# A change to a kernel

A Trainium2 kernel in raw Bass for eight cores. Each change is traced through the code before it is run; then its result is given, and at the end why.

## The inputs

From the reference program:

~~~python
D_MODEL = 1024
BATCH = 2
SEQ = 8192
DEPTH = 1
MEM_LEN = 256
CONV_CH = 512
CONV_WIDTH = 31
N_HEADS = 8
N_KV_HEADS = 2
HEAD_DIM = 64
GQ = N_HEADS // N_KV_HEADS
ATTN_W = N_HEADS * HEAD_DIM
KV_W = N_KV_HEADS * HEAD_DIM
WINDOW = 128
BLOCK = 128
D_MIX = CONV_CH + ATTN_W
D_IN = 2 * CONV_CH + ATTN_W + 2 * KV_W
MEM_HEADS = 4
MEM_HEAD_DIM = D_MODEL // MEM_HEADS
N_GROUPS = 4
EXPERTS_PER_GROUP = 4
N_EXPERTS = N_GROUPS * EXPERTS_PER_GROUP
TOP_K = 2
D_EXPERT = D_MODEL // 2
ALPHA = (2.0 * DEPTH) ** 0.25
BETA = (8.0 * DEPTH) ** -0.25
LN_EPS = 1e-5
kernel_name = 'hybrid_conformer_swa_sink_memory_hmoe'
def setup_inputs(seed: int = 0) -> dict:
    key = jax.random.key(seed)
    ks = jax.random.split(key, 26)
    L = DEPTH
    def nrm(k, shape, scale):
        return jax.random.normal(k, shape, jnp.float32) * scale
    return {
        'x': nrm(ks[0], (BATCH, SEQ, D_MODEL), 1.0),
        'mem': nrm(ks[1], (BATCH, MEM_LEN, D_MODEL), 1.0),
        'w_in': nrm(ks[2], (L, D_MODEL, D_IN), D_MODEL ** -0.5),
        'b_in': nrm(ks[3], (L, D_IN), 0.01),
        'w_dw': nrm(ks[4], (L, CONV_WIDTH, CONV_CH), CONV_WIDTH ** -0.5),
        'b_dw': nrm(ks[5], (L, CONV_CH), 0.01),
        'g_conv_norm': 1.0 + nrm(ks[6], (L, CONV_CH), 0.02),
        'b_conv_norm': nrm(ks[7], (L, CONV_CH), 0.01),
        'attn_sinks': nrm(ks[8], (L, N_HEADS), 0.5),
        'w_out': nrm(ks[9], (L, D_MIX, D_MODEL), BETA * D_MIX ** -0.5),
        'g_ln1': 1.0 + nrm(ks[10], (L, D_MODEL), 0.02),
        'b_ln1': nrm(ks[11], (L, D_MODEL), 0.01),
        'w_mq': nrm(ks[12], (L, D_MODEL, D_MODEL), D_MODEL ** -0.5),
        'w_mkv': nrm(ks[13], (L, D_MODEL, 2 * D_MODEL), D_MODEL ** -0.5),
        'w_mo': nrm(ks[14], (L, D_MODEL, D_MODEL), BETA * D_MODEL ** -0.5),
        'g_ln2': 1.0 + nrm(ks[15], (L, D_MODEL), 0.02),
        'b_ln2': nrm(ks[16], (L, D_MODEL), 0.01),
        'w_group': nrm(ks[17], (L, D_MODEL, N_GROUPS), D_MODEL ** -0.5),
        'b_group': nrm(ks[18], (L, N_GROUPS), 0.01),
        'w_router': nrm(ks[19], (L, N_GROUPS, D_MODEL, EXPERTS_PER_GROUP), D_MODEL ** -0.5),
        'b_router': nrm(ks[20], (L, N_GROUPS, EXPERTS_PER_GROUP), 0.01),
        'w_gate': nrm(ks[21], (L, N_EXPERTS, D_MODEL, D_EXPERT), D_MODEL ** -0.5),
        'w_up': nrm(ks[22], (L, N_EXPERTS, D_MODEL, D_EXPERT), D_MODEL ** -0.5),
        'w_down': nrm(ks[23], (L, N_EXPERTS, D_EXPERT, D_MODEL), BETA * D_EXPERT ** -0.5),
        'g_ln3': 1.0 + nrm(ks[24], (L, D_MODEL), 0.02),
        'b_ln3': nrm(ks[25], (L, D_MODEL), 0.01),
    }
~~~

## The kernel

This version passes the check below. Parts that the changes do not touch are left out, as marked.

~~~python
import numpy as np
from contextlib import ExitStack
import concourse.bass as bass
import concourse.mybir as mybir
from concourse.bass_utils import run_bass_kernel_spmd
F32, BF16 = mybir.dt.float32, mybir.dt.bfloat16
I32, U8, F16 = mybir.dt.int32, mybir.dt.uint8, mybir.dt.float16
ds = bass.ds
AF = mybir.ActivationFunctionType
ALU = mybir.AluOpType
AX = mybir.AxisListType
NCORES = 8
D = 1024
SEQ = 8192
TOK = 2048
NG = 4
GT = 512
HALO = 128
XW = HALO + TOK
ALPHA = 2.0 ** 0.25
EPS = 1e-5
NEG = -30000.0
NSEM = 100
# ... lines 24 to 29 stand in the diff
        self.ap = ap
        self.w = None
        self.r = {}
        self.dsem = None
        self.dcnt = 0
        self.name = name
class Eng:
    def __init__(self, name, sem):
        self.name = name
        self.sem = sem
        self.count = 0
        self.observed = {}
        self.ops = []
class Sched:
    def __init__(self, nc, stack):
# ... lines 45 to 48 left out
        self.engs = {}
        for n in ("pe", "act", "dve", "pool", "sp"):
            self.engs[n] = Eng(n, self.newsem("e_" + n))
        self.pending_dma = {}
        pool = list(self.sem_pool)
        with self.nc.Block() as block:
            @block.sync
            def _(h):
# ... lines 57 to 61 left out
    def _collect(self, e, reads, writes):
        deps = {}
        def add(tok, raw):
            if tok is None:
                return
            sem, val = tok
            if sem is e.sem:
                if e.name == "pe":
                    return
            k = sem.name if hasattr(sem, "name") else id(sem)
            k = id(sem)
            if e.observed.get(k, 0) >= val:
                return
            if k not in deps or deps[k][1] < val:
                deps[k] = (sem, val)
        for t in reads:
            add(t.w, True)
        for t in writes:
            add(t.w, False)
            for tok in t.r.values():
                add(tok, False)
        waits = list(deps.values())
        for sem, val in waits:
            e.observed[id(sem)] = val
        return waits
    def op(self, eng, fn, reads=(), writes=(), inc=True, attach=True):
        e = self.engs[eng]
        waits = self._collect(e, reads, writes)
        if inc:
            e.count += 1
            tok = (e.sem, e.count)
        else:
            tok = (e.sem, e.count + 1)
        for t in reads:
            t.r[id(e.sem)] = tok
        for t in writes:
            t.w = tok
            t.r = {}
        esem = e.sem
        can_attach = attach and eng in ("act", "dve", "pool")
        def emit(h):
            ws = list(waits)
            last = ws.pop() if (ws and can_attach) else None
            for sem, val in ws:
                h.wait_ge(sem, val)
            ins = fn(h)
            if last is not None:
                ins._wait_ge(last[0], last[1])
            if inc:
                ins.then_inc(esem, 1)
        e.ops.append(emit)
    def dma(self, queue, out_ap, in_ap, reads=(), writes=(), sem_tile=None, track=True, after=(),
            **kw):
# ... lines 115 to 121 stand in the diff
        st.dcnt += 1
        tok = (st.dsem, 16 * st.dcnt)
        for t in reads:
            t.r[id(st.dsem)] = tok
# ... lines 126 to 128 left out
        if track:
            self.pending_dma[id(st.dsem)] = tok
        dsem = st.dsem
        def emit(h):
            for sem, val in waits:
                h.wait_ge(sem, val)
            fn(h).then_inc(dsem, 16)
        e.ops.append(emit)
    def wait_all_dma(self, eng="sp"):
# ... lines 138 to 140 left out
        def emit(h):
            for sem, val in toks:
                h.wait_ge(sem, val)
        e.ops.append(emit)
    def flush(self):
        self.wait_all_dma("sp")
# ... lines 147 to 155 left out
def build_program():
# ... lines 157 to 159 left out
        return dt(name, list(shape), dtype, kind="ExternalInput").ap()
# ... lines 161 to 177 left out
    wexp = din("wexp", [16, 128, 12288])
# ... lines 179 to 183 left out
    x2b = dt("x2b", [TOK, D], BF16, kind="Internal").ap()
# ... lines 185 to 187 left out
    with ExitStack() as stack:
        S = Sched(nc, stack)
        ec = stack.enter_context
        def sb(name, shape, dtype, st=None):
            return (st or stack).enter_context(nc.sbuf_tensor(name, list(shape), dtype))
# ... lines 193 to 222 left out
        cst_t, dw_t, rc_t = T(name="consts"), T(name="dw"), T(name="rc")
# ... lines 224 to 226 left out
        for dst, src, t_ in plist:
            S.dma("sp", dst[:], src, writes=[], sem_tile=t_)
        for t_ in (par_t, dw_t, rc_t):
            t_.w = (t_.dsem, 16 * t_.dcnt)
        sinkexp = sb("sinkexp", [128, 4], F32)
        sinkexp_t = T(name="sinkexp")
        S.op("act", lambda h: h.activation(out=sinkexp[:], in_=par_sinks[:], func=AF.Exp),
# ... lines 234 to 250 stand in the diff
                          :, p * 4096:(p + 1) * 4096],
                      wexp[e, :, p * 4096:(p + 1) * 4096], after=after, writes=[], sem_tile=t_, track=False,
# ... lines 253 to 267 stand in the diff
        def colsl(c):
            return slice(c * 128, (c + 1) * 128)
        def layernorm(z_ap, z_t, nch, ones_ap, outs, tmp, ntok=GT, post=None):
            for c in range(nch):
                ln_pre(z_ap, z_t, c, tmp, ntok)
            ln_post(z_ap, z_t, nch, ones_ap, outs, tmp, ntok, post)
        def ln_pre(z_ap, z_t, c, tmp, ntok=GT, cast_eng="dve"):
            zb, zb_t, z2b, z2b_t = tmp[0:4]
            if cast_eng == "act":
                S.op("act", lambda h, c=c: h.activation(out=zb[:, c, :ntok], in_=z_ap(c), func=AF.Copy),
# ... lines 278 to 327 left out
            tt_ = sb(pfx + "tt", [128, 2, GT], F32, st)
            return (zb, [T() for _ in range(nch)], z2b, [T() for _ in range(nch)], rstd, T(), nmr, nmr_t,
                    msq, msq_t, tt_, [T() for _ in range(2)])
        with ExitStack() as st:
# ... lines 332 to 361 left out
            yc_t = [T() for _ in range(4)]
# ... lines 363 to 370 left out
            def load_kv(n):
                S.dma("pool", wkv[n % 2][:], w_mkv[:, n * 512:(n + 1) * 512].rearrange("(c p) m -> p c m", p=128),
                      writes=[wkv_t[n % 2]], sem_tile=wkv_t[n % 2])
            def mem_kv(n):
                w = wkv[n % 2]
                if n < 2:
                    for c in range(4):
                        pb, pb_t = bank()
# ... lines 379 to 384 left out
                else:
                    for mc in range(2):
                        pb, pb_t = bank()
# ... lines 388 to 397 left out
            def load_x(gi):
                src = xT[:, HALO + gi * GT: HALO + (gi + 1) * GT]
                S.dma("pool", xb[gi % 2][:, :, :], src.rearrange("(c p) t -> p c t", p=128), writes=[xb_t[gi % 2]],
                      sem_tile=xb_t[gi % 2])
            def load_win(n):
                S.dma("pool", win[:, :, n * 256:(n + 1) * 256],
                      w_in[:, n * 256:(n + 1) * 256].rearrange("(c p) m -> p c m", p=128), writes=[win_t[n]],
                      sem_tile=win_t[n])
# ... lines 406 to 451 left out
            S.dma("pool", xh[:], xT[:, 0:HALO].rearrange("(c p) t -> p c t", p=128), writes=[xh_t], sem_tile=xh_t)
            for n in (4, 5):
                load_win(n)
            S.dma("pool", cst[:], consts, writes=[cst_t], sem_tile=cst_t)
            S.dma("pool", msk[:], masks, writes=[msk_t], sem_tile=msk_t)
            build_diag(0)
            build_diag(1)
            for gi in range(NG):
# ... lines 460 to 471 left out
                if gi + 1 < NG:
                    load_x(gi + 1)
                if gi == 0:
                    S.dma("pool", memb[:], memT.rearrange("(c p) t -> p c t", p=128), writes=[memb_t],
                          sem_tile=memb_t)
                    load_kv(0)
                if gi < 3:
                    load_kv(gi + 1)
                else:
# ... lines 481 to 487 stand in the diff
                        build_diag(2 + j)
                kv(xb[buf], xb_t[buf], GT, 128, 1, kb_t, vb_t)
                for j in range(4):
                    pq, pq_t = bank()
                    proj((8 + j) * 128, xb[buf], xb_t[buf], 0, GT, pq, pq_t)
# ... lines 493 to 495 left out
                if gi == 0:
                    halo()
                g = gi
                gc = slice(g * GT, (g + 1) * GT)
                def conv_chunk(j):
                    pc, pc_t = bank()
                    for tap in range(31):
                        mm(pc[:, :], pc_t, diag[:, j * 31 + tap, :], hbuf[:, j, 2 + tap:2 + tap + GT],
                           [diag_t[j], hh_t[j], hb_t[j]], tap == 0, tap == 30)
                    S.op("act", lambda h, j=j, pc=pc: h.activation(
# ... lines 506 to 513 stand in the diff
                              lambda c, gc=gc: ymix[:, c, gc], lambda c, g=g: ymT[c][g])], lt)
                def scores(b):
                    bp = b % 2
                    first = (g == 0 and b == 0)
                    qv = qb[:, :, b * 128:(b + 1) * 128]
# ... lines 519 to 531 left out
                def pv(b):
# ... lines 533 to 535 left out
                    pl_, pl_t = bank()
                    n = 0
                    for kv in range(2):
                        for po in range(2):
                            idx = kv * 2 + po
                            slot = b + po
# ... lines 542 to 575 left out
        with ExitStack() as st:
# ... lines 577 to 580 left out
            for q4 in range(4):
                S.dma("pool", wmq[:, :, q4 * 256:(q4 + 1) * 256],
                      w_mq[:, q4 * 256:(q4 + 1) * 256].rearrange("(c p) m -> p c m", p=128),
                      writes=[wmq_t[q4]], sem_tile=wmq_t[q4])
            for hf in range(2):
                S.dma("pool", wmo[:, :, hf * 512:(hf + 1) * 512],
                      w_mo[:, hf * 512:(hf + 1) * 512].rearrange("(c p) m -> p c m", p=128),
                      writes=[wmo_t[hf]], sem_tile=wmo_t[hf])
            NXT = 12
            xt = sb("xt", [128, NXT, D], F32, st)
            xt_l = [T() for _ in range(NXT)]
            xt_t = [T() for _ in range(NXT)]
            xt_s = [T() for _ in range(4)]
            def load_xt(g):
                for q in range(4):
                    tt = 4 * g + q
                    S.dma("sp", xt[:, tt % NXT, :], xtok[tt * 128:(tt + 1) * 128, :], writes=[xt_t[tt % NXT]],
                          sem_tile=xt_l[tt % NXT])
            load_xt(0)
            lng = sb("lng", [128, 4, D], F32, st)
            lng_t = T()
            for i in range(4):
                S.dma("sp", lng[:, i, :], lnrow[:, i * D:(i + 1) * D].to_broadcast([128, D]), writes=[],
                      sem_tile=lng_t)
            wrt = sb("wrt", [128, 8, 20], F32, st)
            S.dma("sp", wrt[:], w_rt.rearrange("p (c n) -> p c n", c=8), writes=[], sem_tile=lng_t)
# ... lines 607 to 615 stand in the diff
            qm_t = [T() for _ in range(8)]
            pmb = sb("pmb", [128, 2, 2, GT], BF16, st)
            pm_t = [[T(), T()], [T(), T()]]
            rl = sb("rl", [128, 2, GT], F32, st)
            rl_t = [T(), T()]
# ... lines 621 to 623 left out
            lnst_t = [T() for _ in range(8)]
            def skew(n, stages):
                ns = len(stages)
                for step in range(n + ns - 1):
                    for s_ in reversed(range(ns)):
                        i = step - s_
                        if 0 <= i < n:
                            stages[s_](i)
            def ln_stages(g, gi):
                lb = 2 * gi
                def s_b(q):
                    m = lnst[:, lb + q, :]
                    t_ = lnst_t[lb + q]
                    S.op("act", lambda h: h.activation(out=m[:, 15:16], in_=m[:, 14:15], func=AF.Ln),
                         reads=[t_], writes=[t_])
                    S.op("act", lambda h: h.activation(out=m[:, 16:17], in_=m[:, 15:16], func=AF.Exp, scale=-0.5),
                         reads=[t_], writes=[t_])
                    S.op("dve", lambda h: h.scalar_tensor_tensor(out=m[:, 17:18], in0=m[:, 12:13], scalar=-1.0,
                                                                 in1=m[:, 16:17], op0=ALU.mult, op1=ALU.mult),
                         reads=[t_], writes=[t_])
                def s_c(q):
                    m = lnst[:, lb + q, :]
                    i = (4 * g + q) % NXT
                    S.op("act", lambda h: h.activation(out=xt[:, i, :], in_=xt[:, i, :], func=AF.Identity,
                                                       scale=m[:, 16:17], bias=m[:, 17:18]),
                         reads=[lnst_t[lb + q], xt_t[i]], writes=[xt_t[i]])
                def s_d(q):
                    i = (4 * g + q) % NXT
                    S.op("dve", lambda h: h.tensor_tensor(out=xt[:, i, :], in0=xt[:, i, :], in1=lng[:, gi, :],
                                                          op=ALU.mult),
                         reads=[lng_t, xt_t[i]], writes=[xt_t[i]])
# ... lines 655 to 662 stand in the diff
                i = tt % NXT
                for hf in range(2):
                    pb, pb_t = bank()
                    hs = slice(hf * 512, (hf + 1) * 512)
                    for k in range(8):
                        mm(pb[:, :], pb_t, lhs(k), wt(hf)[:, k, :], [wt_t[hf]] + rd(k), k == 0, k == 7)
                    S.op("dve", lambda h, pb=pb, hs=hs: h.scalar_tensor_tensor(
                        out=xt[:, i, hs], in0=xt[:, i, hs], scalar=ALPHA, in1=pb[:, :], op0=ALU.mult, op1=ALU.add),
                        reads=[pb_t, xt_t[i]], writes=[xt_t[i]])
                m = lnst[:, lb + q, :]
                for hf in range(2):
                    S.op("dve", lambda h, hf=hf: h.bn_stats(out=m[:, 6 * hf:6 * hf + 6],
                                                            in_=xt[:, i, hf * 512:(hf + 1) * 512]),
                         reads=[xt_t[i]], writes=[lnst_t[lb + q]])
                S.op("dve", lambda h: h.bn_aggr(out=m[:, 12:14], in_=m[:, 0:12]), reads=[lnst_t[lb + q]],
# ... lines 678 to 704 stand in the diff
                    for k in range(8):
                        mm(pb[:, :], pb_t, wmq[:, k, colsl(c)], x1T[:, k, :], [wmq_t[c // 2], x1T_t], k == 0, k == 7)
                    S.op("act", lambda h, c=c, pb=pb: h.activation(out=qm[:, c, :], in_=pb[:, :], func=AF.Copy),
                         reads=[pb_t], writes=[qm_t[c]])
            def s3(g):
# ... lines 710 to 719 left out
                def pvh(hd):
                    par = hd % 2
                    pl_, pl_t = bank()
# ... lines 723 to 728 left out
                    for dc in range(2):
# ... lines 730 to 733 left out
                        S.op("dve", lambda h, po_=po_, dc=dc: h.tensor_tensor(
                            out=qm[:, 2 * hd + dc, :], in0=po_[:, :], in1=rl[:, par, :], op=ALU.mult),
# ... lines 736 to 741 left out
            def s4(g):
                def s_a(q):
                    ln_a(g, q, 4, lambda k: qm[:, k, q * 128:(q + 1) * 128],
                         lambda hf: wmo[:, :, hf * 512:(hf + 1) * 512], wmo_t, lambda k: [qm_t[k]])
# ... lines 746 to 754 stand in the diff
            def router(g):
                for q in range(4):
                    tt = 4 * g + q
                    i = tt % NXT
                    b2 = q % 2
                    for hf in range(2):
                        pb, pb_t = bank()
                        for j in range(4):
                            k = hf * 4 + j
                            S.op("pe", lambda h, pb=pb, k=k, j=j, i=i: h.transpose(
                                out=pb[:, j * 128:(j + 1) * 128], in_=xt[:, i, k * 128:(k + 1) * 128],
                                identity=idf[:]),
                                reads=[xt_t[i], par_t], writes=[pb_t], inc=(j == 3))
                        S.op("act" if hf else "dve",
# ... lines 769 to 773 left out
                             reads=[pb_t], writes=[x2T_t[b2][hf]])
                    pb, pb_t = bank()
                    for k in range(8):
                        mm(pb[:, 0:20], pb_t, x2T[:, b2, k, :], wrt[:, k, :], [x2T_t[b2][k // 4], lng_t],
                           k == 0, k == 7)
                    S.op("dve", lambda h, pb=pb, tt=tt: h.tensor_tensor(out=lg[:, tt, :], in0=pb[:, 0:20],
                                                                        in1=par_brt[:, :], op=ALU.add),
                         reads=[pb_t, rc_t], writes=[lg_t])
                    if g == 0:
                        tl = 4 * (NG - 1) + q
# ... lines 784 to 790 stand in the diff
            def run4(g):
                s_a, fin = s4(g)
                skew(4, [s_a] + ln_stages(g, 2) + [fin])
            run1(0)
            tr1(0)
# ... lines 796 to 801 stand in the diff
                    router(g - 1)
                run4(g)
# ... lines 804 to 822 stand in the diff
                S.dma("sp", lng3[:, i, :], lnrow[:, (4 + i) * D:(5 + i) * D].to_broadcast([128, D]), writes=[],
                      sem_tile=lng3_t)
            lng3_t.w = (lng3_t.dsem, 16 * lng3_t.dcnt)
            i48 = rc[:, 0:48]
# ... lines 827 to 831 left out
            ones48 = rc[:, 512:560]
            R = sb("R", [128, 16, 48], F32, st)
# ... lines 834 to 845 left out
            tr = R[:, :, 23]
# ... lines 847 to 886 left out
            QI = sb("QI", [128, 256], I32, st)
            Q_t = T()
            def qop(eng, fn, reads=(), writes=()):
                S.op(eng, fn, reads=[Q_t, rc_t] + list(reads), writes=[Q_t] + list(writes))
# ... lines 891 to 899 left out
            nbi = QI[:, 0:16]
            posi = sb("posi", [128, 32], I32, st)
            posi_t = T()
            pli = QI[:, 16:48]
            pbi = QI[:, 48:80]
            qop("dve", lambda h: h.tensor_tensor_scan(C, smask, to[:, 0:256], 0.0, op0=ALU.mult, op1=ALU.add),
                reads=[to_t])
            qop("dve", lambda h: h.tensor_tensor(out=pf, in0=C, in1=rk[:, 0:256], op=ALU.add), reads=[rk_t])
            qop("dve", lambda h: h.tensor_tensor(out=pf, in0=pf, in1=to[:, 0:256], op=ALU.subtract), reads=[to_t])
# ... lines 909 to 914 stand in the diff
            qop("dve", lambda h: h.scalar_tensor_tensor(
                out=pf.rearrange("p (e t) -> p e t", t=16), in0=bexc.unsqueeze(2).to_broadcast([128, 16, 16]),
                scalar=128.0, in1=pf.rearrange("p (e t) -> p e t", t=16), op0=ALU.mult, op1=ALU.add))
            for c in range(2):
                qop("dve", lambda h, c=c: h.tensor_tensor(out=pt2, in0=pf, in1=M12[:, c, :], op=ALU.mult),
                    reads=[R_t])
                qop("dve", lambda h, c=c: h.tensor_reduce(out=posf[:, 16 * c:16 * c + 16],
                                                          in_=pt2.rearrange("p (e t) -> p t e", t=16),
                                                          axis=AX.X, op=ALU.add))
            qop("dve", lambda h: h.tensor_copy(out=posi[:], in_=posf), writes=[posi_t])
            qop("dve", lambda h: h.tensor_scalar(pli, posi[:], 127, None, op0=ALU.bitwise_and), reads=[posi_t])
            qop("dve", lambda h: h.tensor_scalar(pbi, posi[:], 7, None, op0=ALU.arith_shift_right), reads=[posi_t])
# ... lines 927 to 931 left out
            S.op("dve", lambda h: h.tensor_tensor(out=Am[:], in0=i48.unsqueeze(1).to_broadcast([128, 32, 48]),
                                                  in1=pbf.unsqueeze(2).to_broadcast([128, 32, 48]),
                                                  op=ALU.is_equal), reads=[Q_t, rc_t], writes=[Am_t])
            S.op("dve", lambda h: h.tensor_tensor(out=Am[:], in0=Am[:],
                                                  in1=tval.unsqueeze(2).to_broadcast([128, 32, 48]),
                                                  op=ALU.mult), reads=[Am_t, rc_t], writes=[Am_t])
            S.op("dve", lambda h: h.tensor_tensor(out=Bm[:], in0=i128.unsqueeze(1).to_broadcast([128, 32, 128]),
                                                  in1=plf.unsqueeze(2).to_broadcast([128, 32, 128]),
                                                  op=ALU.is_equal), reads=[Q_t, rc_t], writes=[Bm_t])
            ix, ix_t = banks[2]
            for i in range(32):
                S.op("pe", lambda h, i=i: h.matmul(ix[:, 0:48], lhsT=Bm[:, i, :], rhs=Am[:, i, :], start=i == 0,
                                                   stop=i == 31), reads=[Am_t, Bm_t], writes=[ix_t], inc=(i == 31))
            idx = sb("idx", [128, 48], I32, st)
# ... lines 946 to 952 stand in the diff
            tab_t = T()
# ... lines 954 to 997 stand in the diff
                S.dmaf("pool", lambda h: h.indirect_dma_start(
                    out=xg[:, b % 3, :], out_offset=None, in_=x2b[:, :],
                    in_offset=bass.IndirectOffsetOnAxis(ap=idx[:, b:b + 1], axis=0)),
                    reads=[idx_t] + x2b_t, writes=[xg_t[b % 3]], sem_tile=xg_t[b % 3])
            xgT = sb("xgT", [128, 2, 8, 128], BF16, st)
            xgT_t = [T(), T()]
# ... lines 1004 to 1008 left out
            hT_t = [T(), T()]
# ... lines 1010 to 1012 left out
            Y_t = [T() for _ in range(3)]
# ... lines 1014 to 1017 left out
            def tx(b):
                pb, pb_t = banks[4]
                pv_ = pb[:, :].bitcast(BF16)
                i = b % 2
                for k in range(8):
                    S.op("pe", lambda h, k=k: h.transpose(out=pv_[:, k * 128:(k + 1) * 128],
                                                          in_=xg[:, b % 3, k * 128:(k + 1) * 128], identity=ident_b),
                         reads=[xg_t[b % 3], cst_t], writes=[pb_t], inc=(k == 7))
                S.op("act", lambda h: h.activation(out=xgT[:, i, :, :].rearrange("p a b -> p (a b)"), in_=pv_[:, :],
                                                   func=AF.Copy),
                     reads=[pb_t], writes=[xgT_t[i]])
            def gu(b, half):
                i = b % 2
                pb, pb_t = banks[2 * i + half]
# ... lines 1032 to 1038 stand in the diff
                else:
                    S.op("dve", lambda h: h.tensor_tensor(out=hx[:, i, :], in0=sgm[:, i, :], in1=pb[:, :],
                                                          op=ALU.mult),
                         reads=[sgm_t[i], pb_t], writes=[hx_t[i]])
            def ht(b):
                i = b % 2
                pb, pb_t = banks[5]
                pv_ = pb[:, :].bitcast(BF16)
                for k in range(4):
                    S.op("pe", lambda h, k=k: h.transpose(out=pv_[:, k * 128:(k + 1) * 128],
                                                          in_=hx[:, i, k * 128:(k + 1) * 128], identity=ident_b),
                         reads=[hx_t[i], cst_t], writes=[pb_t], inc=(k == 3))
                S.op("dve", lambda h: h.tensor_copy(out=hT[:, i, :], in_=pv_[:, 0:512]),
                     reads=[pb_t], writes=[hT_t[i]])
            def dn(b):
                i = b % 2
                for hf in range(2):
                    pb, pb_t = banks[6 + hf]
                    for fc in range(4):
# ... lines 1058 to 1074 stand in the diff
            tx(0)
            for b in range(NBLK + 1):
                if b < NBLK:
                    gu(b, 0)
                if b >= 1:
                    reg_w(b - 1, 16, 24)
                    ht(b - 1)
                if b < NBLK:
                    gu(b, 1)
                    if b + 1 < NBLK:
                        reg_w(b + 1, 0, 16)
                        tx(b + 1)
                        if b + 3 < NBLK:
# ... lines 1088 to 1096 stand in the diff
            zf = sb("zf", [128, NF, D], F32, st)
            zf_l = [T() for _ in range(NF)]
            zf_s = [T() for _ in range(NF)]
            zf_t = [T() for _ in range(NF)]
            fst = sb("fst", [128, NF, 20], F32, st)
            fst_t = [T() for _ in range(NF)]
            dg = sb("dg", [128, 32], F32, st)
            rop("dve", lambda h: h.tensor_reduce(out=gsum, in_=gd, axis=AX.X, op=ALU.add))
            rop("dve", lambda h: h.reciprocal(out=gp, in_=gsum))
            rop("dve", lambda h: h.tensor_tensor(out=d21, in0=m2, in1=m1, op=ALU.subtract))
            rop("act", lambda h: h.activation(out=d21, in_=d21, func=AF.Exp))
            rop("dve", lambda h: h.tensor_scalar(s1v, d21, 1.0, None, op0=ALU.add))
            rop("dve", lambda h: h.reciprocal(out=s1v, in_=s1v))
            rop("dve", lambda h: h.tensor_tensor(out=s2v, in0=d21, in1=s1v, op=ALU.mult))
            rop("dve", lambda h: h.tensor_tensor(out=s1v, in0=s1v, in1=gp, op=ALU.mult))
            rop("dve", lambda h: h.tensor_tensor(out=s2v, in0=s2v, in1=gp, op=ALU.mult))
            def f_a(t):
                i = t % NF
                S.dma("sp", zf[:, i, :], x2f[t * 128:(t + 1) * 128, :], reads=x2f_t, writes=[zf_t[i]],
                      sem_tile=zf_l[i])
                for c in range(2):
# ... lines 1118 to 1124 stand in the diff
                                                   scale=s1v[:, t:t + 1]),
                     reads=[R_t, y12_t[0][i]], writes=[y12_t[0][i]])
                S.op("dve", lambda h: h.scalar_tensor_tensor(out=zf[:, i, :], in0=zf[:, i, :], scalar=ALPHA,
                                                             in1=y12[:, 0, i, :], op0=ALU.mult, op1=ALU.add),
                     reads=[y12_t[0][i], zf_t[i]], writes=[zf_t[i]])
                S.op("dve", lambda h: h.scalar_tensor_tensor(out=zf[:, i, :], in0=y12[:, 1, i, :],
                                                             scalar=s2v[:, t:t + 1],
                                                             in1=zf[:, i, :], op0=ALU.mult, op1=ALU.add),
                     reads=[y12_t[1][i], zf_t[i], R_t], writes=[zf_t[i]])
# ... lines 1134 to 1154 left out
            def f_d(t):
# ... lines 1156 to 1162 left out
                S.dma("sp", outp[t * 128:(t + 1) * 128, :], zf[:, i, :], reads=[zf_t[i]], writes=[],
                      sem_tile=zf_s[i])
# ... lines 1165 to 1179 left out
def prepare_inputs(inp):
# ... lines 1181 to 1202 left out
    wexp = np.empty((16, 128, 12288), np.float32)
# ... lines 1204 to 1223 left out
    on = np.ones((128, 128), np.float32)
# ... lines 1225 to 1262 left out
~~~

## The check

Each version is built for the chip and then run in the instruction-level simulator with its race detector on. The run must end, and the outputs must be finite and agree with the reference within bounds. A version can fail by a data race, a semaphore race, a deadlock, NaN or inf, wrong values, a read of memory that it has not written, or a refusal by the build. The simulator fills memory that was never written with NaN and refuses most reads of bytes that still belong to an earlier tile.

## Change 1, to the kernel above

~~~diff
--- before.py
+++ after.py
@@ -24,6 +24,7 @@
 NRING = 4
 NBLK = 47
 EXPB = 24576
+DIRECT = 4
 class T:
     __slots__ = ("ap", "w", "r", "dsem", "dcnt", "name", "wsame")
     def __init__(self, ap=None, name=""):
@@ -115,7 +116,7 @@
         self.dmaf(queue, lambda h: h.dma_start(out=out_ap, in_=in_ap, **kw), reads, writes, sem_tile, track, after)
     def dmaf(self, queue, fn, reads=(), writes=(), sem_tile=None, track=True, after=()):
         e = self.engs[queue]
-        waits = self._collect(e, list(reads) + list(after), writes)
+        waits = self._collect(e, list(reads), list(writes) + list(after))
         st = sem_tile
         if st.dsem is None:
             st.dsem = self.newsem("d")
@@ -234,17 +235,17 @@
              reads=[par_t], writes=[sinkexp_t])
         lg = sb("lg", [128, 16, 20], F32)
         lg_t = T(name="lg")
-        x2b_t = [T(), T()]
+        x2b_t = [T() for _ in range(4)]
         x2f_t = [T() for _ in range(4)]
         wbf_t = [T(name=f"wbf{i}") for i in range(4)]
         staged = {"n": 0}
         def stage(n, after=()):
             for _ in range(n):
                 i = staged["n"]
-                if i == 48:
+                if i == 18:
                     return
                 staged["n"] = i + 1
-                e, p = i // 3, i % 3
+                e, p = DIRECT + 2 * (i // 3), i % 3
                 t_ = wbf_t[i % 4]
                 S.dma("pool",
                       wbf[e * 128 * 12288:(e + 1) * 128 * 12288].rearrange("(p f) -> p f", p=128)[
@@ -253,15 +254,22 @@
                       max_dma_last_dim=8192)
                 t_.w = (t_.dsem, 16 * t_.dcnt)
         mid = ec(ExitStack())
+        RB = (nc.sbuf_base + 31) // 32 * 32
+        z8 = nc.alloc_sbuf_tensor_at("sb8", [128, NRING * EXPB], U8, offset=RB)
         ymix = sb("ymix", [128, 8, TOK], BF16, mid)
         ymT = [[T(name=f"ym{c}_{g}") for g in range(NG)] for c in range(8)]
+        xb = [sb("xb0", [128, 8, GT], BF16, mid)]
+        wkv = [sb("wkv0", [128, 8, 512], BF16, mid)]
         kmT = sb("kmT", [128, 8, 256], BF16, mid)
         kmT_t = T()
         vm = sb("vm", [128, 2, D], BF16, mid)
-        xb = [sb("xb0", [128, 8, GT], BF16, mid)]
-        wkv = [sb("wkv0", [128, 8, 512], BF16, mid)]
+        vm_t = T()
         xb_t = [T() for _ in range(2)]
         wkv_t = [T() for _ in range(2)]
+        pl_t = [T() for _ in range(NRING)]
+        def preload(r, busy=()):
+            S.dma("pool", z8[:, r * EXPB:(r + 1) * EXPB].bitcast(BF16), wexp[r], writes=[pl_t[r]] + list(busy),
+                  sem_tile=pl_t[r], max_dma_last_dim=8192)
         wout = [wkv[0], xb[0]]
         wout_t = [wkv_t[0], xb_t[0]]
         vm_t = T()
@@ -481,7 +489,7 @@
                     for hf in range(2):
                         S.dma("pool", wout[hf][:], w_out[:, hf * 512:(hf + 1) * 512].rearrange(
                             "(c p) m -> p c m", p=128), writes=[wout_t[hf]], sem_tile=wout_t[hf])
-                stage(1 if gi == 0 else 2)
+                stage(0 if gi == 0 else 1)
                 for j in range(4):
                     glu(j, xb[buf], xb_t[buf], 0, GT, 32, hb_t[j])
                     if gi == 0 and j < 2:
@@ -506,8 +514,7 @@
                         out=yc[:, j, :], in_=pc[:, :], func=AF.Identity, bias=par_cpar[:, j:j + 1]),
                         reads=[pc_t, par_t], writes=[yc_t[j]])
                     ln_pre(lambda c: yc[:, c, :], lambda c: yc_t[c], j, lt)
-                    if j < 3:
-                        stage(1, [yc_t[j]])
+                    stage(1, [yc_t[j]])
                 def conv_ln():
                     ln_post(lambda c: yc[:, c, :], lambda c: yc_t[c], 4, ones512,
                             [(AF.Silu, lambda c: par_cpar[:, 4 + c:5 + c], lambda c: par_cpar[:, 8 + c:9 + c], [],
@@ -607,9 +614,9 @@
             lng_t.w = (lng_t.dsem, 16 * lng_t.dcnt)
             load_xt(1)
             load_xt(2)
-            xbf = sb("xbf", [128, 2, D], BF16, st)
-            xbf_t = [T(), T()]
-            xbf_s = [T(), T()]
+            xbf = sb("xbf", [128, 7, D], BF16, st)
+            xbf_t = [T() for _ in range(8)]
+            xbf_s = [T() for _ in range(8)]
             x1T = sb("x1T", [128, 8, GT], BF16, st)
             x1T_t = T()
             qm = sb("qm", [128, 8, GT], BF16, st)
@@ -655,8 +662,6 @@
                     S.op("pool", lambda h: h.tensor_tensor(out=xt[:, i, :], in0=xt[:, i, :], in1=lng[:, gi + 1, :],
                                                            op=ALU.add),
                          reads=[lng_t, xt_t[i]], writes=[xt_t[i]])
-                    if g > 0 or gi > 0:
-                        stage(1)
                 return [s_b, s_c, s_d]
             def ln_a(g, q, lb, lhs, wt, wt_t, rd):
                 tt = 4 * g + q
@@ -678,27 +683,26 @@
                      writes=[lnst_t[lb + q]])
                 S.op("dve", lambda h: h.tensor_scalar(m[:, 14:15], m[:, 13:14], EPS, None, op0=ALU.add),
                      reads=[lnst_t[lb + q]], writes=[lnst_t[lb + q]])
-            def cast_x(g, q):
+            def cast_x(g, q, c):
                 i = (4 * g + q) % NXT
-                S.op("act", lambda h: h.activation(out=xbf[:, q % 2, :], in_=xt[:, i, :], func=AF.Copy),
-                     reads=[xt_t[i]], writes=[xbf_t[q % 2]])
+                S.op("act", lambda h: h.activation(out=xbf[:, c + q % (4 if c == 0 else 3), :], in_=xt[:, i, :], func=AF.Copy),
+                     reads=[xt_t[i]], writes=[xbf_t[c + q % (4 if c == 0 else 3)]])
             def s1(g):
                 def s_a(q):
                     c0 = (4 * g + q) * 128
                     ln_a(g, q, 0, lambda k: ymix[:, k, c0:c0 + 128], lambda hf: wout[hf], wout_t, lambda k: [ymT[k][g]])
-                def fin(q):
-                    cast_x(g, q)
+                def tr(q):
                     pb, pb_t = bank()
                     pv_ = pb[:, :].bitcast(BF16)
                     for k in range(8):
                         S.op("pe", lambda h, k=k: h.transpose(out=pv_[:, k * 128:(k + 1) * 128],
-                                                              in_=xbf[:, q % 2, k * 128:(k + 1) * 128],
+                                                              in_=xbf[:, q, k * 128:(k + 1) * 128],
                                                               identity=ident_b),
-                             reads=[xbf_t[q % 2], cst_t], writes=[pb_t], inc=(k == 7))
+                             reads=[xbf_t[q], cst_t], writes=[pb_t], inc=(k == 7))
                     S.op("dve", lambda h: h.tensor_copy(out=x1T[:, :, q * 128:(q + 1) * 128],
                                                         in_=pv_.rearrange("p (k t) -> p k t", k=8)),
                          reads=[pb_t], writes=[x1T_t])
-                return s_a, fin
+                return s_a, tr
             def s2(g):
                 for c in range(8):
                     pb, pb_t = bank()
@@ -746,9 +750,9 @@
                 def fin(q):
                     tt = 4 * g + q
                     i = tt % NXT
-                    cast_x(g, q)
-                    S.dma("sp", x2b[tt * 128:(tt + 1) * 128, :], xbf[:, q % 2, :], reads=[xbf_t[q % 2]],
-                          writes=[x2b_t[q % 2]], sem_tile=xbf_s[q % 2])
+                    cast_x(g, q, 4)
+                    S.dma("sp", x2b[tt * 128:(tt + 1) * 128, :], xbf[:, 4 + q % 3, :], reads=[xbf_t[4 + q % 3]],
+                          writes=[x2b_t[q]], sem_tile=xbf_s[4 + q % 3])
                     S.dma("sp", x2f[tt * 128:(tt + 1) * 128, :], xt[:, i, :], reads=[xt_t[i]],
                           writes=[x2f_t[q]], sem_tile=xt_s[q])
                 return s_a, fin
@@ -784,7 +788,7 @@
                         S.dma("sp", xt[:, tl % NXT, :], xtok[tl * 128:(tl + 1) * 128, :], writes=[xt_t[tl % NXT]],
                               sem_tile=xt_l[tl % NXT])
             def run1(g):
-                skew(4, [s1(g)[0]] + ln_stages(g, 0))
+                skew(4, [s1(g)[0]] + ln_stages(g, 0) + [lambda q: cast_x(g, q, 0)])
             def tr1(g):
                 for q in range(4):
                     s1(g)[1](q)
@@ -796,6 +800,10 @@
             for g in range(NG):
                 if g + 1 < NG:
                     run1(g + 1)
+                if g == 2:
+                    busy = [t_ for c in range(8) for t_ in ymT[c]] + xb_t[:1] + wkv_t[:1]
+                    preload(0, busy)
+                    preload(1, busy)
                 s2(g)
                 s3(g)
                 if g > 0:
@@ -804,19 +812,15 @@
                 if g + 1 < NG:
                     tr1(g + 1)
             router(NG - 1)
-            stage(48)
+            stage(18)
             S.flush()
         mid.close()
         with ExitStack() as st:
-            RB = (nc.sbuf_base + 31) // 32 * 32
             ring = sb("ring", [128, NRING, 12288], BF16, st)
-            z8 = nc.alloc_sbuf_tensor_at("sb8", [128, NRING * EXPB], U8, offset=RB)
-            wl_t = [T() for _ in range(NRING)]
             wsrc = wbf.bitcast(U8)
-            for r in range(NRING):
-                S.dma("sp", z8[:, r * EXPB:(r + 1) * EXPB],
-                      wsrc[r * 128 * EXPB:(r + 1) * 128 * EXPB].rearrange("(p f) -> p f", p=128),
-                      reads=wbf_t, writes=[wl_t[r]], sem_tile=wl_t[r])
+            wdir = wexp.rearrange("e p f -> (e p f)").bitcast(U8)
+            preload(2)
+            preload(3)
             lng3 = sb("lng3", [128, 2, D], F32, st)
             lng3_t = T()
             for i in range(2):
@@ -909,6 +913,7 @@
             ne = C.rearrange("p (e t) -> p e t", t=16)[:, :, 15]
             qop("dve", lambda h: h.tensor_scalar(nbi, ne, 127.0, None, op0=ALU.add))
             qop("dve", lambda h: h.tensor_scalar(nbi, nbi, 7, None, op0=ALU.arith_shift_right))
+            qop("dve", lambda h: h.tensor_scalar(nbi, nbi, 1, None, op0=ALU.max))
             qop("dve", lambda h: h.tensor_copy(out=nbf, in_=nbi))
             qop("dve", lambda h: h.tensor_tensor_scan(binc, ones48[:, 0:16], nbf, 0.0, op0=ALU.mult, op1=ALU.add))
             qop("dve", lambda h: h.tensor_tensor(out=bexc, in0=binc, in1=nbf, op=ALU.subtract))
@@ -946,7 +951,7 @@
             idx_t = T()
             S.op("dve", lambda h: h.tensor_copy(out=idx[:], in_=ix[:, 0:48]), reads=[ix_t], writes=[idx_t])
             V = sb("V", [1, 1152], F32, st)
-            VI = sb("VI", [1, 64], I32, st)
+            VI = sb("VI", [1, 96], I32, st)
             V_t = T()
             tabW = sb("tabW", [1, 48, 24], I32, st)
             tabL = sb("tabL", [1, 48, 4], I32, st)
@@ -954,44 +959,59 @@
             def vop(fn, writes=()):
                 S.op("dve", fn, reads=[V_t, Q_t, rc_t], writes=[V_t] + list(writes))
             cmp = V[:, 0:768].rearrange("p (b e) -> p b e", e=16)
-            Ev, chg, rks, slf, of1 = (V[:, 768 + 48 * j:816 + 48 * j] for j in range(5))
+            Ev, chg, xn, slf, of1, vld = (V[:, 768 + 48 * j:816 + 48 * j] for j in range(6))
             vop(lambda h: h.tensor_tensor(out=cmp, in0=i48[0:1, :].unsqueeze(2).to_broadcast([1, 48, 16]),
                                           in1=binc[0:1, :].unsqueeze(1).to_broadcast([1, 48, 16]), op=ALU.is_ge))
             vop(lambda h: h.tensor_reduce(out=Ev, in_=cmp, axis=AX.X, op=ALU.add))
             vop(lambda h: h.tensor_scalar(Ev, Ev, 15.0, None, op0=ALU.min))
-            vop(lambda h: h.memset(chg[:, 0:1], 1.0))
-            vop(lambda h: h.tensor_tensor(out=chg[:, 1:48], in0=Ev[:, 1:48], in1=Ev[:, 0:47], op=ALU.not_equal))
-            vop(lambda h: h.tensor_tensor_scan(rks, ones48[0:1, :], chg, 0.0, op0=ALU.mult, op1=ALU.add))
-            vop(lambda h: h.tensor_scalar(VI[:, 0:48], rks, -1.0, None, op0=ALU.add))
+            vop(lambda h: h.tensor_copy(out=VI[:, 0:48], in_=Ev))
             vop(lambda h: h.tensor_scalar(VI[:, 0:48], VI[:, 0:48], NRING - 1, None, op0=ALU.bitwise_and))
             vop(lambda h: h.tensor_scalar(slf, VI[:, 0:48], float(EXPB), float(RB), op0=ALU.mult, op1=ALU.add))
             vop(lambda h: h.tensor_tensor(out=tabW[:], in0=slf.unsqueeze(2).to_broadcast([1, 48, 24]),
                                           in1=koff[0:1, :].unsqueeze(1).to_broadcast([1, 48, 24]), op=ALU.add),
                 writes=[tab_t])
-            vop(lambda h: h.scalar_tensor_tensor(out=of1, in0=rks, scalar=-1.0, in1=Ev, op0=ALU.add,
-                                                 op1=ALU.is_equal))
-            vop(lambda h: h.scalar_tensor_tensor(out=of1, in0=Ev, scalar=float(NRING), in1=of1, op0=ALU.is_lt,
-                                                 op1=ALU.mult))
-            vop(lambda h: h.tensor_tensor(out=of1, in0=chg, in1=of1, op=ALU.mult))
-            vop(lambda h: h.tensor_tensor(out=chg, in0=chg, in1=of1, op=ALU.subtract))
-            vop(lambda h: h.scalar_tensor_tensor(out=of1, in0=Ev, scalar=float(128 * EXPB), in1=chg,
-                                                 op0=ALU.mult, op1=ALU.mult))
-            vop(lambda h: h.scalar_tensor_tensor(out=tabL[:, :, 0], in0=chg, scalar=-1.0, in1=of1,
-                                                 op0=ALU.add, op1=ALU.add), writes=[tab_t])
-            vop(lambda h: h.tensor_copy(out=tabL[:, :, 1], in_=slf), writes=[tab_t])
+            vop(lambda h: h.memset(chg[:, 0:1], 0.0))
+            vop(lambda h: h.tensor_tensor(out=chg[:, 1:48], in0=Ev[:, 1:48], in1=Ev[:, 0:47], op=ALU.not_equal))
+            vop(lambda h: h.tensor_scalar(xn, Ev, float(NRING - 1), None, op0=ALU.add))
+            vop(lambda h: h.scalar_tensor_tensor(out=vld, in0=xn, scalar=15.0, in1=chg, op0=ALU.is_le, op1=ALU.mult))
+            vop(lambda h: h.tensor_copy(out=VI[:, 0:48], in_=xn))
+            vop(lambda h: h.tensor_scalar(VI[:, 48:96], VI[:, 0:48], NRING - 1, None, op0=ALU.bitwise_and))
+            vop(lambda h: h.tensor_scalar(tabL[:, :, 0], VI[:, 48:96], float(EXPB), float(RB), op0=ALU.mult, op1=ALU.add),
+                writes=[tab_t])
+            vop(lambda h: h.tensor_scalar(VI[:, 48:96], VI[:, 0:48], 1, None, op0=ALU.bitwise_and))
+            vop(lambda h: h.tensor_tensor(out=slf, in0=VI[:, 48:96], in1=vld, op=ALU.mult))
+            vop(lambda h: h.tensor_tensor(out=vld, in0=vld, in1=slf, op=ALU.subtract))
+            for col, sel_, size in ((1, vld, 128 * EXPB), (2, slf, 256 * EXPB)):
+                vop(lambda h, sel_=sel_, size=size: h.scalar_tensor_tensor(
+                    out=of1, in0=xn, scalar=float(size), in1=sel_, op0=ALU.mult, op1=ALU.mult))
+                vop(lambda h, sel_=sel_, col=col: h.scalar_tensor_tensor(
+                    out=tabL[:, :, col], in0=sel_, scalar=-1.0, in1=of1, op0=ALU.add, op1=ALU.add), writes=[tab_t])
             pregs = [[nc.tensor.alloc_register(f"w{s_}_{k}") for k in range(24)] for s_ in range(2)]
             prv = [[bass.RuntimeValue.of_register_unchecked(r, min_val=RB, max_val=RB + NRING * EXPB - 1024, guaranteed_mod_val=0,
                                                             out_of_modulus=32) for r in rs] for rs in pregs]
+            def dyn(r, hi):
+                return bass.RuntimeValue.of_register_unchecked(r, min_val=0, max_val=hi, guaranteed_mod_val=0,
+                                                               out_of_modulus=1024)
+            def slot(r):
+                v = bass.RuntimeValue.of_register_unchecked(r, min_val=RB, max_val=RB + (NRING - 1) * EXPB,
+                                                            guaranteed_mod_val=0, out_of_modulus=32)
+                return z8[:, ds(v - RB, EXPB)]
             lregs = [nc.sync.alloc_register(f"l{i}") for i in range(2)]
-            loff = bass.RuntimeValue.of_register_unchecked(lregs[0], min_val=0, max_val=15 * 128 * EXPB,
-                                                           guaranteed_mod_val=0, out_of_modulus=1024)
-            ldst = bass.RuntimeValue.of_register_unchecked(lregs[1], min_val=RB, max_val=RB + (NRING - 1) * EXPB,
-                                                           guaranteed_mod_val=0, out_of_modulus=32)
+            dregs = [nc.gpsimd.alloc_register(f"d{i}") for i in range(3)]
+            src_s = wsrc[ds(dyn(lregs[1], 15 * 128 * EXPB), 128 * EXPB)].rearrange("(p f) -> p f", p=128)
+            src_d = wdir[ds(dyn(dregs[2], 15 * 256 * EXPB), 256 * EXPB)].rearrange("(p f) -> p f", p=128).bitcast(F32)
+            dst_s, dst_d = slot(lregs[0]), slot(dregs[0]).bitcast(BF16)
+            ls_t = [T() for _ in range(4)]
+            ld_t = [T() for _ in range(4)]
             def load_w(b):
                 S.op("sp", lambda h: h.reg_load(lregs, tabL[0:1, b, 0:2]), reads=[tab_t], inc=False)
-                S.dma("sp", z8[:, ds(ldst - RB, EXPB)], wsrc[ds(loff, 128 * EXPB)].rearrange("(p f) -> p f", p=128),
-                      reads=wbf_t, writes=wl_t if b < NRING else [wl_t[b % NRING]], sem_tile=wl_t[b % NRING],
+                S.dma("sp", dst_s, src_s, reads=wbf_t, writes=[ls_t[b % 4]], sem_tile=ls_t[b % 4],
                       bounds_check="skip_entire_dma")
+                S.op("pool", lambda h: h.reg_load(dregs, tabL[0:1, b, 0:3]), reads=[tab_t], inc=False)
+                S.dma("pool", dst_d, src_d, writes=[ld_t[b % 4]], sem_tile=ld_t[b % 4],
+                      bounds_check="skip_entire_dma", max_dma_last_dim=8192)
+            def w_deps(b):
+                return pl_t[:min(b, 3) + 1] + [ls_t[(b - 3) % 4], ld_t[(b - 3) % 4]]
             xg = sb("xg", [128, 3, D], BF16, st)
             xg_t = [T() for _ in range(3)]
             def gather_x(b):
@@ -1032,7 +1052,7 @@
                 for k in range(8):
                     S.op("pe", lambda h, k=k, pb=pb, half=half: h.matmul(
                         pb[:, :], lhsT=xgT[:, i, k, :], rhs=wv(b, 8 * half + k), start=k == 0, stop=k == 7),
-                        reads=[xgT_t[i], wl_t[b % NRING]], writes=[pb_t], inc=(k == 7))
+                        reads=[xgT_t[i]] + w_deps(b), writes=[pb_t], inc=(k == 7))
                 if half == 0:
                     S.op("act", lambda h: h.activation(out=sgm[:, i, :], in_=pb[:, :], func=AF.Silu),
                          reads=[pb_t], writes=[sgm_t[i]])
@@ -1058,17 +1078,17 @@
                         S.op("pe", lambda h, fc=fc, pb=pb, hf=hf: h.matmul(
                             pb[:, :], lhsT=hT[:, i, fc * 128:(fc + 1) * 128], rhs=wv(b, 16 + 2 * fc + hf),
                             start=fc == 0, stop=fc == 3),
-                            reads=[hT_t[i], wl_t[b % NRING]], writes=[pb_t], inc=(fc == 3))
+                            reads=[hT_t[i]] + w_deps(b), writes=[pb_t], inc=(fc == 3))
                     if hf == 0:
                         S.op("act", lambda h, pb=pb: h.activation(out=yb[:, b % 3, 0:512], in_=pb[:, :], func=AF.Copy),
                              reads=[pb_t], writes=[yb_t[b % 3][0]])
                     else:
                         S.op("dve", lambda h, pb=pb: h.tensor_copy(out=yb[:, b % 3, 512:1024], in_=pb[:, :]),
                              reads=[pb_t], writes=[yb_t[b % 3][1]])
+                if 1 <= b + 1 <= NBLK - 4:
+                    load_w(b + 1)
                 S.dma("sp", Yd[b * 128:(b + 1) * 128, :], yb[:, b % 3, :], reads=yb_t[b % 3], writes=[Y_t[b % 3]],
                       sem_tile=yb_s[b % 3])
-            for b in range(NRING):
-                load_w(b)
             for b in range(3):
                 gather_x(b)
             reg_w(0, 0, 16)
@@ -1088,9 +1108,9 @@
                             gather_x(b + 3)
                 if b >= 1:
                     dn(b - 1)
-                    if b - 1 + NRING < NBLK:
-                        load_w(b - 1 + NRING)
             NF = 6
+            y_free = [T()]
+            y_free[0].r = {id(S.engs["pe"].sem): (S.engs["pe"].sem, S.engs["pe"].count)}
             y12 = ring[:, 0:2, :].rearrange("p a b -> p (a b)").bitcast(F32)[:, 0:2 * NF * D].rearrange(
                 "p (c i d) -> p c i d", c=2, i=NF)
             y12_t = [[T() for _ in range(NF)] for _ in range(2)]
@@ -1118,7 +1138,8 @@
                     S.dmaf("pool", lambda h, c=c: h.indirect_dma_start(
                         out=y12[:, c, i, :], out_offset=None, in_=Yd[:, :],
                         in_offset=bass.IndirectOffsetOnAxis(ap=posi[:, 16 * c + t:16 * c + t + 1], axis=0)),
-                        reads=[posi_t] + Y_t, writes=[y12_t[c][i]] + wl_t, sem_tile=y12_t[c][i])
+                        reads=[posi_t] + Y_t, writes=[y12_t[c][i]], after=y_free if t == 0 and c == 0 else (),
+                        sem_tile=y12_t[c][i])
             def f_b(t):
                 i = t % NF
                 S.op("act", lambda h: h.activation(out=y12[:, 0, i, :], in_=y12[:, 0, i, :], func=AF.Copy,
~~~

### Trace

1. The hunks in order.
- `DIRECT = 4` is a new constant.
- `dmaf` moves `after` from the read side to the write side of `_collect`.
- `x2b_t` goes from 2 to 4 tiles. `stage` stops at 18 pieces and targets `e = DIRECT + 2*(i//3)`.
- `RB`/`z8` are created before `ymix`. xb0 and wkv0 are placed straight after `ymix`, and `preload` is added.
- `stage` calls are thinned in phase 1 and removed from `ln_stages`.
- `xbf` goes from 2 to 7 rows. `cast_x` takes a base `c`, and the x1 cast moves into `run1`.
- `preload(0)` and `preload(1)` run at g == 2, `preload(2)` and `preload(3)` after the flush.
- `nbi` is clamped to at least 1, `VI` is widened to 96, and the tables are rewritten.
- `load_w` issues an SP DMA and a Pool DMA. `w_deps` replaces `wl_t`, and `y_free` replaces it in `f_a`.

2. `after` hunk. `_collect` on the write side adds `t.w` and every `t.r`. For `stage(1, [yc_t[j]])` this waits for the writer and readers of `yc`, all emitted earlier. `dmaf` sets tokens only on `reads` and `writes`, so nothing else shifts. Closed.

3. Staging. Calls in phase 1: gi=0 gives 0+4, gi=1 gives 1+4, gi=2 gives 5, gi=3 the remaining 4, 18 in all. i=0..17 gives e = 4,6,8,10,12,14, with three pieces each. `t_.w = (t_.dsem, 16 * t_.dcnt)` is the full total per semaphore, so a reader waits for every piece.

4. Aliasing of slots 0 and 1. `ymix` is 8*2048*2 = 32768 bytes, xb0 8192, wkv0 8192: 49152 = 2*EXPB. kmT begins exactly at slot 2. Is anything in those bytes used after `preload(0, busy)`? At g=2 the call follows `run1(3)`, the last `s1` that reads `ymix` and `wout`. `tr1(3)` reads `xbf`, not `ymix` or `wout`. `busy` holds all `ymT`, `xb_t[0]` and `wkv_t[0]`, passed as writes, so the PE tokens are waited for. `preload(1)` also waits for preload(0), harmlessly. Every wait is on something emitted earlier, so no cycle forms.

5. Slots 2 and 3 are filled after `S.flush()` and `mid.close()`. The flush body is partly left out; the same boundary already separates all engines' reuse of phase 2 memory. Whether `alloc_sbuf_tensor_at` moves `sbuf_base` is not printed; the explicit offset suggests that it does not. Some build risk stays.

6. `xbf`. x1 casts go to rows 0..3, x2 casts to rows 4+q%3 = 4,5,6,4. Could `xbf_s[4]`, shared by q=0 and q=3, be a semaphore race? The cast for q=3 writes `xbf_t[4]`, which waits for the read token of the q=0 DMA, and the q=3 DMA waits for the cast. One DMA per semaphore is in flight. `run1(g+1)` overwrites rows 0..3 only after the reads in `tr1(g)`, through `xbf_t[q]`. Closed.

7. Space in phase 2 grows by 10240 bytes. Visible parts: mid 57344; wmq and wmo 32768; xt 49152; lng 16384; wrt 640; xbf 14336; x1T and qm 16384; pmb and rl 8192; lnst about 640; x2T presumably 8192; lg 1280. That is about 205312 of about 212,800, leaving about 7,500 for constants. `rc` needs at least 2240, and idf, cst, dw and the parameters are small. The total cannot be formed, but it plausibly fits.

8. Semaphores. Visible users before come to about 87: 5 engines, 5 constants, 4 wbf, 4 xb and wkv, 7 win, 2 others, 6 wmq and wmo, 16 xt, lng, 2 xbf, 4 ring, lng3, 3 xg, 3 yb, 12 zf, 12 y12. The change adds 8 for `ls_t`/`ld_t` and 1 for `xbf_s`: 96 against `NSEM = 100`.

9. Block count. Does the clamp overflow 47 blocks? With k empty experts the sum is at most k + (4096 + 127*(16-k))/128 = 47.875 + k/128, below 48 for k ≤ 15. It fits. Ev therefore rises by exactly one at each change, and Ev[b] ≤ b.

10. Tables. V has 384/48 = 8 fields and six are used. At a change to expert E, xn = E+3 and its slot is (E+3)&3 = (E-1)&3, the expert just finished. Even xn puts xn*3145728 in column 1, odd xn puts xn*6291456 in column 2, and other entries are -1. The largest, 94371840, is 15 times a multiple of 2^20, exact in fp32. 256*EXPB = 128*12288*4, one fp32 expert. E ≥ 1 gives xn ≥ 4, and the even ones are precisely those staged. `slf` is reused only after `tabW` is written. `load_w` loads `lregs` as (slot, even) and `dregs` as (slot, even, odd), matching `dyn(lregs[1])` and `dyn(dregs[2])`. The Pool DMA casts, which the Trainium skill's DMA page allows only on SWDGE.

11. Write after read on the ring. `load_w(c)` is emitted in `dn(c-1)` after its matmuls and writes `ls_t[c%4]` and `ld_t[c%4]`. Block b reads index (b-3)%4 = (b+1)%4, so block c-1 reads index c%4. c=1: `dn(0)` reads index 1 and load 1 waits for it. c=20: `dn(19)` reads 16%4 = 0 = 20%4. c=43: `dn(42)` reads 39%4 = 3 = 43%4. Each load waits for the last matmul of the outgoing expert.

12. Read after write. Expert E+3, loaded at c, is first used at or after block c+3. When `gu(b,0)` is emitted, loads up to b-1 exist, and index (b-3)%4 holds load b-3. By `dn(b)` load b exists but load b+1 does not, so the token is still b-3. Earlier loads were waited for by earlier blocks on PE. Experts 0..3 are covered by `pl_t[:min(b,3)+1]`, since Ev[b] ≤ b. The last useful change, to expert 12, leaves blocks for 12..15, so c ≤ 43 = NBLK-4.

13. Pool `reg_load` now takes the attached-wait path. Could a register be read before the table exists? Even if the load split into several instructions, `gather_x(3)` precedes it on Pool and waits for the PE's `tx(0)`, behind `reg_w(0)`. That helper's body is left out, but it must read the tables. Whether the returned object accepts `_wait_ge`, and how a Pool DMA treats `skip_entire_dma`, is not printed; these are residual risks.

14. Final reuse. y12 takes 2*6*1024*4 = 49152 bytes, slots 0 and 1. `y_free` carries the final PE count, and the first Pool gather waits for it; the other gathers issue behind it. Block 46 waited for load 43, so no ring load is outstanding.

15. The forecast is a pass. The riskiest access is the dynamic Pool load into a ring slot. It is closed by `[ls_t[(b - 3) % 4], ld_t[(b - 3) % 4]]` together with the placement of `load_w(b + 1)` after the matmuls in `dn(b)`. What remains is build risk from space and from the unseen `reg_load` and bounds-check behaviour.

Verdict before the run: it passes the check (chance of passing: 77 in 100).

### Result

The version passed the check. It also gave the right result on a Trainium2 chip.

## Why change 1 passed

A near version failed with a data race:

~~~text
RaceCondition: Single-core race (core 0)
READ(sb8_158) without proper synchronization with prior op WRITE(sb8_158) that updates s67 to 16, but this READ only waited on s67 >= 0. The prior op is SDMA packets on HWDGE queue of SP (qSPDynamicHW) engines 0,1,2,3,4,5,6,7,8,9,10,11,12,13,14,15 (#66 on engine 0).
Prior Instruction I-8527 :  SP DMACopy out=[dt.uint8@sb8_158_set:R[SP_l0][[98304, 128], [1, 24576]], R64[SP_bcreg0_lo:SP_bcreg0_hi]] in=[dt.uint8@wbf_set:R[SP_l1][[24576, 128], [1, 24576]], R64[SP_bcreg0_lo:SP_bcreg0_hi]] queue=qSPDynamicHW mode=Copy oob_is_err=False cce_op=AluOpType.bypass single_packet=False ant_dge_precooked=True  update:S[s67]+=16
[cut]
~~~

From that version to this one:

~~~diff
--- before.py
+++ after.py
@@ -1012,5 +1012,5 @@
                       bounds_check="skip_entire_dma", max_dma_last_dim=8192)
             def w_deps(b):
-                return pl_t[:b + 1] if b < 4 else [ls_t[(b - 3) % 4], ld_t[(b - 3) % 4]]
+                return pl_t[:min(b, 3) + 1] + [ls_t[(b - 3) % 4], ld_t[(b - 3) % 4]]
             xg = sb("xg", [128, 3, D], BF16, st)
             xg_t = [T() for _ in range(3)]
~~~

The weakest point is the first loads into the ring. `load_w(b + 1)` is issued in `dn(b)` with `writes=[ls_t[b % 4]]` and `[ld_t[b % 4]]` inside the helper. It waits for PE only if earlier matmuls listed those tiles as reads, because `op` records `t.r[id(e.sem)] = tok` for each read. In `w_deps`, block b lists index (b-3)%4, so blocks 0, 1, 2 and 3 list 1, 2, 3 and 0. These are the tiles that loads 1, 2, 3 and 4 write. None of them has a writer yet. Their only work here is to make each load wait for the outgoing block.

The near version returned `pl_t[:b + 1] if b < 4`, so loads 1 to 4 carried no PE wait. If expert 0 fills one block, load 1 puts expert 4 into slot 0 while `dn(0)` may still read it. The message fits this: an SP write through `SP_l0`, the first on its semaphore (`s67 to 16`), seen before a READ that waited only for `s67 >= 0`. The cut text does not name the reader; a PE matmul of blocks 0 to 3 is likely. The preload waits are the same in both versions for b < 4, and already observed by PE afterwards. The rule comes from the code's `_collect`/`op` bookkeeping.

The trace in hindsight. The forecast was right. Step 11 decided it: "c=1: `dn(0)` reads index 1 and load 1 waits for it" is exactly the ordering the near version lacked. It did not spell out that loads 2 to 4 rest on the same early entries. One statement is false, without effect on the forecast: step 1 says that the `stage` calls are thinned in phase 1, but each `gi` asks for as many pieces as before (1+3 became 0+4 for gi=0, 2+3 became 1+4 for the others); only the cap of 18 cuts the last one. Steps 5, 7, 8 and 13 rested partly on left-out lines or a guess: the allocator base, the space total, the semaphore total, and `reg_load` with `skip_entire_dma`. The pass settles that the kernel builds and that these work as used in this run. The chip result adds one correct run, not a proof of ordering for other routings.

To carry over. When a ring's first loads use fresh dependency tiles and are passed no others for the old readers, such as `busy` or `y_free`, check that the blocks before them list those same tiles as reads, since the write-after-read wait in this bookkeeping then comes only from there. A wait list shortened for the first blocks can keep every data wait and still drop that ordering.
